# A change to a kernel

A Trainium2 kernel in Tile for eight cores. Each change is traced through the code before it is run; then its result is given, and at the end why.

## The inputs

From the reference program:

~~~python
D_MODEL = 1024
BATCH = 1
SEQ = 1024
DEPTH = 1
GRID_W = 64
CTX_LEN = 256
N_MIXERS = 2
N_MOD = 6
NORM_EPS = 1e-6
NA_HEADS = 16
NA_HEAD_DIM = D_MODEL // NA_HEADS
NA_WIN_H = 8
NA_WIN_W = 16
HY_FILTER_WIDTH = 64
HY_EMB_DIM = 33
HY_BANDS = (HY_EMB_DIM - 1) // 2
HY_SHORT_WIDTH = 3
HY_DECAY_TARGET = 1e-2
HY_SHORT_DECAY_PCT = 0.3
HY_LONG_DECAY_PCT = 1.5
D_FF = 2816
FFN_CONV_WIDTH = 3
kernel_name = 'hybrid_na_hyena_diffusion_block'
~~~

The reference program's inputs, by name, type and shape, before any split over the cores:

~~~text
x: bfloat16 [1, 1024, 1024]
c: bfloat16 [1, 1024]
ctx: bfloat16 [1, 256, 1024]
c_ctx: bfloat16 [1024]
l0_w_mod: bfloat16 [1024, 6144]
l0_b_mod: bfloat16 [6144]
l0_norm1: bfloat16 [1024]
l0_norm2: bfloat16 [1024]
l0_na_w_qkv: bfloat16 [1024, 3072]
l0_na_q_gain: bfloat16 [64]
l0_na_k_gain: bfloat16 [64]
l0_na_rpb: bfloat16 [16, 15, 31]
l0_na_w_o: bfloat16 [1024, 1024]
l0_ffn_w_up: bfloat16 [1024, 5632]
l0_ffn_conv_w: bfloat16 [3, 2816]
l0_ffn_conv_b: bfloat16 [2816]
l0_ffn_w_down: bfloat16 [2816, 1024]
l1_w_mod: bfloat16 [1024, 6144]
l1_b_mod: bfloat16 [6144]
l1_norm1: bfloat16 [1024]
l1_norm2: bfloat16 [1024]
l1_hy_w_in: bfloat16 [1024, 3072]
l1_hy_b_in: bfloat16 [3072]
l1_hy_short_w: bfloat16 [3, 3072]
l1_hy_short_b: bfloat16 [3072]
l1_hy_f_w1: bfloat16 [33, 64]
l1_hy_f_b1: bfloat16 [64]
l1_hy_f_w2: bfloat16 [64, 64]
l1_hy_f_b2: bfloat16 [64]
l1_hy_f_w3: bfloat16 [64, 64]
l1_hy_f_b3: bfloat16 [64]
l1_hy_f_wout: bfloat16 [64, 2048]
l1_hy_f_freq: bfloat16 [64]
l1_hy_d_bias: bfloat16 [1024]
l1_hy_w_out: bfloat16 [1024, 1024]
l1_hy_b_out: bfloat16 [1024]
l1_ffn_w_up: bfloat16 [1024, 5632]
l1_ffn_conv_w: bfloat16 [3, 2816]
l1_ffn_conv_b: bfloat16 [2816]
l1_ffn_w_down: bfloat16 [2816, 1024]
~~~

## The kernel

This version passes the check below.

~~~python
import numpy as np
import ml_dtypes
from concourse import act_sets, mybir
import concourse.bass as bass
from concourse.replica_groups import get_cc_xor_peer_info
F32 = mybir.dt.float32
BF = mybir.dt.bfloat16
H16 = mybir.dt.float16
ALU = mybir.AluOpType
AF = mybir.ActivationFunctionType
AX = mybir.AxisListType
ET = mybir.EngineType
G8 = [list(range(8))]
CORES = ("core_a", "core_b", "hbm")
D = 1024
KC0 = [0, 8, 24, 40]
NKC = [23, 31, 31, 24]
KR0 = [0, 4]
NKR = [11, 12]
MSK = {0: 0, 1: 1, 2: 1, 3: 2}
NEG = 1.0e30
EPS = 1e-6
def input_shard_spec():
    return {
        "c": (None, CORES),
        "c_ctx": (CORES,),
        "l0_w_mod": (CORES, None),
        "l0_na_rpb": (CORES, None, None),
        "l0_ffn_conv_w": (None, CORES),
        "l0_ffn_conv_b": (CORES,),
    }
def _masks():
    m = np.zeros((128, 6, 12 * 31), np.float32)
    for g in range(2):
        for q3, j in ((0, 0), (1, 1), (2, 3)):
            nk, nc_ = NKR[g], NKC[j]
            for p in range(128):
                qr = 8 * g + p // 16
                qc = 16 * j + p % 16
                r0 = min(max(qr - 4, 0), 8)
                c0 = min(max(qc - 8, 0), 48)
                kr = KR0[g] + np.arange(nk)
                kc = KC0[j] + np.arange(nc_)
                ok = ((kr >= r0) & (kr < r0 + 8))[:, None] & ((kc >= c0) & (kc < c0 + 16))[None, :]
                m[p, g * 3 + q3, : nk * nc_] = np.where(ok, 0.0, NEG).reshape(-1)
    return m.astype(ml_dtypes.bfloat16)
def kernel(tc, ins, outs):
    nc = tc.nc
    import contextlib
    with contextlib.ExitStack() as es:
        cp = es.enter_context(tc.tile_pool(name="const", bufs=1))
        wp = es.enter_context(tc.tile_pool(name="work", bufs=2))
        pp = es.enter_context(tc.tile_pool(name="psum", bufs=2, space=bass.MemoryType.PSUM))
        def T(shape, dt, name, tag=None):
            return cp.tile(shape, dt, name=name, tag=tag or name)
        es.enter_context(tc.manual_schedule(engines={ET.PE, ET.Activation, ET.DVE, ET.SP}))
        def mm_tile():
            return pp.tile([128, 512], F32, tag="mm", name="mm")
        def tpf_tile():
            return pp.tile([128, 512], F32, tag="tp", name="tpf")
        def tp_tile():
            return pp.tile([128, 1024], H16, tag="tp", name="tp")
        def s_tile():
            return pp.tile([128, 1024], F32, tag="S", name="S")
        DEP = mybir.DependencyInfo(mybir.DependencyClass.Sync, mybir.DependencyReason.DATA)
        def after(inst, other):
            tc.add_manual_dep(inst.ins, other.ins.name, DEP, reason="prefetch order")
        wm1 = T([128, 2048], BF, "wm1", "wm1")
        craw = T([128, 2], BF, "craw")
        nc.scalar.dma_start(out=wm1[:, 0:1024], in_=ins["l0_w_mod"][:, 0:1024])
        nc.scalar.dma_start(out=craw[:, 0:1], in_=ins["c"][0].unsqueeze(1))
        nc.scalar.dma_start(out=craw[:, 1:2], in_=ins["c_ctx"][:].unsqueeze(1))
        nc.scalar.dma_start(out=wm1[:, 1024:2048], in_=ins["l0_w_mod"][:, 1024:2048])
        NPAD = 155
        zt = T([1, 1240], BF, "zt")
        nc.vector.memset(zt[:, 0:NPAD], 0.0)
        nc.vector.memset(zt[:, NPAD + 930:1240], 0.0)
        tab = nc.dram_tensor("rpb_tab", [1, 1240], BF)
        pid = nc.sync.partition_id()
        xo = T([128, D], BF, "xo")
        for hf in range(2):
            nc.sync.dma_start(out=xo[hf * 64:(hf + 1) * 64, :], in_=ins["x"][0, bass.ds(pid * 64 + hf * 512, 64), :])
        wqkv = T([128, 8, 384], BF, "wqkv", "wqkv")
        wq_src = ins["l0_na_w_qkv"].rearrange("(k p) f -> p k f", p=128)
        def load_w(i):
            return nc.sync.dma_start(out=wqkv[:, :, i * 128:(i + 1) * 128], in_=wq_src[:, :, bass.ds(pid * 128 + i * 1024, 128)])
        load_w(1)
        idf_d = nc.inline_tensor(np.concatenate([np.eye(128), np.eye(128)[::-1]], axis=1).astype(np.float16), name="ident_h")
        idf = T([128, 256], H16, "idf")
        nc.sync.dma_start(out=idf[:], in_=idf_d[:])
        ident, flip = idf[:, 0:128], idf[:, 128:256]
        load_w(2)
        identb_d = nc.inline_tensor(np.eye(128).astype(ml_dtypes.bfloat16), name="ident_b")
        identb = T([128, 128], BF, "identb")
        nc.sync.dma_start(out=identb[:], in_=identb_d[:])
        vec = T([32, 128], BF, "vec")
        nc.sync.dma_start(out=vec[0:16, :], in_=ins["l0_b_mod"][0:2048].rearrange("(a b) -> a b", b=128))
        nc.sync.dma_start(out=vec[16:24, :], in_=ins["l0_norm1"][:].rearrange("(a b) -> a b", b=128))
        nc.sync.dma_start(out=vec[24:32, :], in_=ins["l0_norm2"][:].rearrange("(a b) -> a b", b=128))
        xc = T([32, D], BF, "xc")
        nc.sync.dma_start(out=xc[:], in_=ins["ctx"][0, bass.ds(pid * 32, 32), :])
        nc.sync.dma_start(out=zt[0:1, NPAD:NPAD + 930], in_=ins["l0_na_rpb"].rearrange("h a b -> (h a b)").unsqueeze(0))
        nc.sync.dma_start(out=tab[:, :], in_=zt[:])
        wz = T([128, 512], BF, "wz", "wdD")
        nc.vector.memset(wz[:], 0.0)
        wps = s_tile()
        def fill(n):
            for i in range(n):
                nc.tensor.matmul(wps[:, 0:512], wz[:, 0:128], wz[:], start=True, stop=True)
        fill(3)
        warm = T([128, 1], F32, "warm")
        nc.vector.memset(warm[:], 1.0)
        nc.scalar.add_instruction(mybir.InstLoadActFuncSet(name=nc.get_next_instruction_name(), act_func_set_id=[a.name for a in act_sets.SETS].index("natural_log_exp_and_others"), engine=ET.Activation, ins=[], outs=[]))
        nc.scalar.activation(warm[:], warm[:], AF.Ln)
        ones = T([128, 1], BF, "ones")
        nc.vector.memset(ones[:], 1.0)
        blk = T([128, 128], BF, "blk")
        nc.vector.memset(blk[:], 0.0)
        for h in range(2):
            nc.vector.memset(blk[64 * h:64 * h + 64, 64 * h:64 * h + 64], 1.0)
        mhalf = T([128, 1], F32, "mhalf")
        nc.vector.memset(mhalf[:], -0.5)
        epsc = T([128, 1], F32, "epsc")
        nc.vector.memset(epsc[:], EPS)
        gT32 = T([128, 14], F32, "gT32")
        nc.vector.memset(gT32[:], 0.0)
        vctx = T([128, 2, 2, 65], H16, "vctx")
        nc.vector.memset(vctx[:, :, :, 64:65], 1.0)
        V2 = T([128, 4, 4, 130], H16, "V2")
        nc.vector.memset(V2[:].rearrange("p i j (h d) -> p (i j h) d", d=65)[:, :, 64:65], 1.0)
        VW = T([128, 2, 4, 256], H16, "VW")
        for i in range(2):
            for j in range(4):
                nc.vector.memset(VW[:, i, j, 8 * NKC[j]:256], 0.0)
        Pst = [T([128, 640], H16, f"P{i}") for i in range(4)]
        for i in range(4):
            nc.vector.memset(Pst[i][:, 509:640], 0.0)
        Bt = {}
        Ball = T([128, 6660], BF, "Ball")
        bpos = 0
        for g in range(2):
            for q3, j in ((0, 0), (1, 1), (2, 3)):
                for h in range(2):
                    bw = 256 + NKR[g] * NKC[j]
                    Bt[g, q3, h] = Ball[:, bpos:bpos + bw]
                    bpos += bw
                    nc.vector.memset(Bt[g, q3, h][:, 0:256], 0.0)
        def rsqrt(out, in_, n):
            nc.scalar.activation(out, in_, AF.Ln, bias=epsc[0:out.shape[0], 0:1], scale=1.0 / n)
            nc.scalar.activation(out, out, AF.Exp, scale=-0.5)
        ss = T([128, 2], F32, "ss")
        sse = T([128, 1], F32, "sse")
        rstd = T([128, 2], F32, "rstd")
        ce = T([128, 2], F32, "ce")
        nc.scalar.activation(ce[:], craw[:], AF.Exp, scale=-1.0)
        nc.vector.tensor_scalar(ce[:], ce[:], 1.0, None, ALU.add)
        nc.vector.reciprocal(ce[:], ce[:])
        sc = T([128, 2], H16, "sc")
        nc.vector.tensor_tensor(sc[:], craw[:], ce[:], ALU.mult)
        fill(4)
        junk = wp.tile([128, D], BF, tag="w2", name="junk", bufs=4)
        nc.scalar.activation(junk[:, 0:512], xo[:, 0:512], AF.Square, accum_out=ss[:, 0:1])
        nc.vector.tensor_tensor_reduce(junk[:, 512:1024], xo[:, 512:1024], xo[:, 512:1024], 1.0 / D, EPS, ALU.mult, ALU.add, sse[:, 0:1])
        nc.scalar.activation(rstd[:, 0:1], ss[:, 0:1], AF.Ln, bias=sse[:, 0:1], scale=1.0 / D)
        nc.scalar.activation(rstd[:, 0:1], rstd[:, 0:1], AF.Exp, scale=-0.5)
        xh = wp.tile([128, D], H16, tag="w2", name="xh", bufs=4)
        mps = mm_tile()
        for ch in range(16):
            nc.tensor.matmul(mps[:, ch * 2:ch * 2 + 2], wm1[:, ch * 128:(ch + 1) * 128], sc[:], start=True, stop=True)
        m1 = T([128, 32], F32, "m1")
        m1all = T([128, 8, 32], F32, "m1all", "mall")
        hown = [T([128, 8, 64], H16, f"hown{i}") for i in range(2)] + [T([128, 8, 32], H16, "hown2")]
        hbig = T([128, 20 * 512], H16, "hbig", "big1")
        hall0 = [hbig[:, 2048 * e:2048 * e + 2048].rearrange("p (s f) -> p s f", s=8) for e in range(2)]
        hall = [hbig[:, 0:4096].rearrange("p (s f) -> p s f", s=8), hbig[:, 4096:8192].rearrange("p (s f) -> p s f", s=8),
                hbig[:, 8192:10240].rearrange("p (s f) -> p s f", s=8)]
        cm0 = tc.collective(replica_groups=G8, shared_outs=[m1all[:], hbig[:]], sems=5)
        cc0 = cm0.__enter__()
        def send_h(i):
            return cc0.remote_dma_broadcast_einops(hall[i], hown[i][:].rearrange("p k r -> p (k r)"), remote_sem=cc0.sems[i], repeat="R p f -> S p R f")
        def wait_h(i, n):
            cc0.wait_inc(cc0.sems[i], n, acquire=[hall[i]])
        m1done = nc.vector.tensor_copy(m1[:], mps[:, 0:32])
        n_m1 = cc0.remote_dma_broadcast_einops(m1all[:], m1[:], remote_sem=cc0.sems[3], repeat="R p f -> S p R f")
        tp = tp_tile()
        tpv = tp[:].rearrange("p (k r) -> p k r", k=8)
        n_h0 = []
        for e in range(2):
            nc.vector.tensor_scalar(xh[:, e * 512:e * 512 + 512], xo[:, e * 512:e * 512 + 512], rstd[:, 0:1], None, ALU.mult)
        for e in range(2):
            ks = slice(4 * e, 4 * e + 4)
            for k in range(4 * e, 4 * e + 4):
                nc.tensor.transpose(tp[:, k * 128:(k + 1) * 128], xh[:, k * 128:(k + 1) * 128], ident)
            nc.vector.tensor_copy(hown[0][:, ks, :], tpv[:, ks, 0:64])
            n_h0.append(cc0.remote_dma_broadcast_einops(hall0[e], hown[0][:, ks, :].rearrange("p k r -> p (k r)"), remote_sem=cc0.sems[(0, 4)[e]], repeat="R p f -> S p R f"))
        h1done = nc.vector.tensor_copy(hown[1][:], tpv[:, :, 64:128])
        n_h1 = send_h(1)
        cc0.wait_inc(cc0.sems[3], n_m1, acquire=[m1all[:]])
        m1s = T([128, 16, 2], F32, "m1s")
        nc.vector.tensor_reduce(m1s[:].rearrange("p k c -> p (k c)"), m1all[:].rearrange("p r f -> p f r"), AX.X, ALU.add)
        vps2 = pp.tile([128, 64], BF, tag="mm", name="vps2")
        nc.tensor.transpose(vps2[:, 0:32], vec[:], identb[0:32, 0:32])
        vecT = T([128, 32], F32, "vecT")
        nc.vector.tensor_copy(vecT[:], vps2[:, 0:32])
        xoT = T([128, 8, 128], BF, "xoT")
        xo_ps = pp.tile([128, 1024], BF, tag="tp", name="xops")
        for k in range(8):
            nc.tensor.transpose(xo_ps[:, k * 128:(k + 1) * 128], xo[:, k * 128:(k + 1) * 128], identb[:])
        N1, N2 = vecT[:, 16:24], vecT[:, 24:32]
        b1p = T([128, 8], F32, "b1p")
        nc.vector.tensor_scalar(b1p[:], vecT[:, 8:16], 1.0, None, ALU.add)
        after(load_w(0), h1done)
        TL = 480
        Tall = T([128, 2, TL], BF, "Tall")
        for h in range(2):
            nc.sync.dma_start(
                out=Tall[:, h, :],
                in_=bass.AP(tensor=tab, offset=NPAD + h * 465 - 132, ap=[[31, 8], [1, 16], [1, TL]]),
            )
        mk_d = nc.inline_tensor(_masks(), name="na_masks")
        mk = T([128, 6, 372], BF, "mk")
        nc.sync.dma_start(out=mk[:, 0:3, :], in_=mk_d[:, 0:3, :])
        gk = T([2, 128], BF, "gk")
        for i, nm in enumerate(("l0_na_q_gain", "l0_na_k_gain")):
            nc.sync.dma_start(out=gk[i:i + 1, :].rearrange("o (h d) -> o h d", h=2),
                              in_=ins[nm][:].unsqueeze(0).unsqueeze(0).broadcast_to([1, 2, 64]))
        cvr = T([4, 352], BF, "cvr")
        nc.sync.dma_start(out=cvr[0:3, :], in_=ins["l0_ffn_conv_w"][:, :])
        nc.sync.dma_start(out=cvr[3:4, :], in_=ins["l0_ffn_conv_b"][:].unsqueeze(0))
        identf_d = nc.inline_tensor(np.eye(64).astype(np.float32), name="ident_f")
        identf = T([64, 64], F32, "identf")
        nc.sync.dma_start(out=identf[:], in_=identf_d[:])
        A1 = T([128, 8, 2], F32, "A1")
        SH1 = T([128, 8, 2], H16, "SH1")
        nc.vector.tensor_tensor(A1[:], m1s[:, 8:16, :], b1p[:].unsqueeze(2).broadcast_to([128, 8, 2]), ALU.add)
        nc.vector.tensor_tensor(A1[:], A1[:], N1.unsqueeze(2).broadcast_to([128, 8, 2]), ALU.mult)
        nc.vector.tensor_tensor(SH1[:], m1s[:, 0:8, :], vecT[:, 0:8].unsqueeze(2).broadcast_to([128, 8, 2]), ALU.add)
        wx = T([128, 8, 384], H16, "wx")
        def scale_w(c, nact):
            cs = slice(c * 128, c * 128 + 128)
            for k in range(8):
                if k >= 8 - nact:
                    nc.scalar.activation(wx[:, k, cs], wqkv[:, k, cs], AF.Identity, scale=A1[:, k, 0:1])
                else:
                    nc.vector.tensor_scalar(wx[:, k, cs], wqkv[:, k, cs], A1[:, k, 0:1], None, ALU.mult)
        bcol = T([128, 4], F32, "bcol")
        def bias_cols(chunks):
            ps = mm_tile()
            for c in chunks:
                for k in range(8):
                    nc.tensor.matmul(ps[:, c:c + 1], wqkv[:, k, c * 128:(c + 1) * 128], SH1[:, k, 0:1], start=(k == 0), stop=(k == 7))
            nc.vector.tensor_copy(bcol[:, chunks[0]:chunks[-1] + 1], ps[:, chunks[0]:chunks[-1] + 1])
        Tn = T([128, 2, TL], BF, "Tn")
        fill(1)
        scale_w(1, 3)
        bias_cols([1])
        for e in range(2):
            cc0.wait_inc(cc0.sems[(0, 4)[e]], n_h0[e], acquire=[hall0[e]])
        qT = T([128, 2, 4, 8, 16], H16, "qT")
        kT = T([128, 1280], H16, "kT")
        qkd = {}
        ps_of, sum_of = {}, {}
        def proj(nm, i, mid=None):
            c = "qkv".index(nm)
            n = 512 if i < 2 else 256
            if nm == "v":
                ps = mm_tile()[:, 0:n]
            elif (nm, i) == ("q", 1):
                ps = mm_tile()[:, 0:n]
                sum_of[nm, i] = pp.tile([128, 512], F32, tag="tp", name="qs")[:, 0:n]
            else:
                S = s_tile()
                ps = S[:, 0:n]
                sum_of[nm, i] = S[:, 512:512 + n]
            ps_of[nm, i] = ps
            hv = hall[i].rearrange("p s (k r) -> p s k r", k=8)
            w = wx if i < 2 else wqkv
            for k in range(8):
                rhs = hall0[k // 4].rearrange("p s (k r) -> p s k r", k=4)[:, :, k % 4, :] if i == 0 else hv[:, :, k, :]
                nc.tensor.matmul(ps, w[:, k, c * 128:(c + 1) * 128], rhs, start=(k == 0), stop=(k == 7))
                if k == 4 and mid:
                    mid()
        def qk_sq(nm, i):
            c = "qkv".index(nm)
            ps = ps_of[nm, i]
            n = ps.shape[1]
            sq = wp.tile([128, 512], BF, tag="sq", name="sq", bufs=2)
            qkd["sq", nm, i] = sq
            if i < 2:
                return nc.scalar.activation(sq[:, 0:n], ps, AF.Square, bias=bcol[:, c:c + 1])
            return nc.scalar.activation(sq[:, 0:n], ps, AF.Square)
        def qk_sum(nm, i):
            n = 512 if i < 2 else 256
            nc.tensor.matmul(sum_of[nm, i], blk[:], qkd["sq", nm, i][:, 0:n], start=True, stop=True)
        def qk_rs(nm, i):
            n = 512 if i < 2 else 256
            rs = qkd["rs", nm, i] = wp.tile([128, 512], F32, tag="w2", name="rs", bufs=4)
            rsqrt(rs[:, 0:n], sum_of[nm, i], 64)
        def qk_fin(nm, i):
            qk_rs(nm, i)
            qk_ap(nm, i)
        def qk_ap(nm, i):
            c = "qkv".index(nm)
            ps = ps_of[nm, i]
            n = ps.shape[1]
            rs = qkd["rs", nm, i]
            if nm == "q":
                qn = wp.tile([128, 512], H16, tag="vt", name="qn", bufs=2)
                nc.vector.scalar_tensor_tensor(qn[:], ps, bcol[:, c:c + 1], rs[:], ALU.add, ALU.mult)
                qkd["q", i] = nc.vector.tensor_scalar(qT[:, i].rearrange("p j u v -> p u j v"), qn[:].rearrange("p (u j v) -> p u j v", u=8, j=4),
                                                      qkg[:, 0:1], None, ALU.mult)
            elif i < 2:
                qkd["k", i] = nc.vector.scalar_tensor_tensor(kT[:, i * 512:i * 512 + 512], ps, bcol[:, c:c + 1], rs[:], ALU.add, ALU.mult)
            else:
                qkd["k", i] = nc.vector.tensor_tensor(kT[:, 1024:1280], ps, rs[:, 0:256], ALU.mult)
        def v_ev(i):
            vt = qkd["v", i] = wp.tile([128, 512], H16, tag="vt", name="vt", bufs=2)
            if i < 2:
                nc.scalar.activation(vt[:], ps_of["v", i], AF.Identity, bias=bcol[:, 2:3])
                v3 = vt[:].rearrange("p (r c) -> p r c", c=64)
                for j in range(4):
                    nc.vector.tensor_copy(VW[:, i, j, 0:8 * NKC[j]].rearrange("p (r c) -> p r c", r=8), v3[:, :, KC0[j]:KC0[j] + NKC[j]])
            else:
                nc.scalar.copy(vt[:, 0:256], ps_of["v", i])
        def v_tp(i):
            tp = tp_tile()
            if i < 2:
                for ii in range(2):
                    for j in range(4):
                        b = (ii * 4 + j) * 128
                        nc.tensor.transpose(tp[:, b:b + 128], VW[:, i, j, 4 * ii * NKC[j]:4 * ii * NKC[j] + 128], ident)
                for ii in range(2):
                    nc.vector.tensor_copy(V2[:, 2 * i + ii].rearrange("p j (h d) -> p j h d", h=2)[:, :, :, 0:64],
                                          tp[:, ii * 512:ii * 512 + 512].rearrange("p (j h d) -> p j h d", j=4, h=2))
            else:
                for ci in range(2):
                    nc.tensor.transpose(tp[:, ci * 128:ci * 128 + 128], qkd["v", i][:, ci * 128:ci * 128 + 128], ident)
                nc.vector.tensor_copy(vctx[:, :, :, 0:64], tp[:, 0:256].rearrange("p (c h d) -> p c h d", c=2, h=2))
        def build_bias(g, part=((0, 0), (1, 1), (2, 3))):
            for q3, j in part:
                for h in range(2):
                    n = NKR[g] * NKC[j]
                    off = 132 + (KR0[g] - 8 * g) * 31 + (KC0[j] - 16 * j)
                    src = Tn[:, h, off:off + NKR[g] * 31].rearrange("p (a b) -> p a b", b=31)[:, :, 0:NKC[j]]
                    nc.vector.tensor_tensor(Bt[g, q3, h][:, 256:256 + n].rearrange("p (a b) -> p a b", b=NKC[j]),
                                            mk[:, g * 3 + q3, 0:n].rearrange("p (a b) -> p a b", b=NKC[j]), src, ALU.subtract)
        proj("k", 0)
        k0mm = qk_sq("k", 0)
        for i in (1,):
            after(nc.sync.dma_start(out=mk[:, 3 * i:3 * i + 3, :], in_=mk_d[:, 3 * i:3 * i + 3, :]), k0mm)
        scale_w(2, 3)
        bias_cols([2])
        proj("v", 0)
        nc.scalar.activation(junk[0:32, :], xc[:], AF.Square, accum_out=ss[0:32, 1:2])
        rsqrt(rstd[0:32, 1:2], ss[0:32, 1:2], D)
        xch = wp.tile([32, D], H16, tag="w2", name="xch", bufs=4)
        nc.vector.tensor_scalar(xch[:], xc[:], rstd[0:32, 1:2], None, ALU.mult)
        tpc = tp_tile()
        for k in range(8):
            nc.tensor.transpose(tpc[:, k * 32:(k + 1) * 32], xch[:, k * 128:(k + 1) * 128], ident[0:32, 0:32])
        hc = wp.tile([128, 8, 32], F32, tag="hc", name="hc", bufs=1)
        nc.vector.tensor_tensor(hc[:], tpc[:, 0:256].rearrange("p (k r) -> p k r", k=8), A1[:, :, 1:2].broadcast_to([128, 8, 32]), ALU.mult)
        hcdone = nc.vector.tensor_tensor(hown[2][:], hc[:], SH1[:, :, 1:2].broadcast_to([128, 8, 32]), ALU.add)
        n_h2 = send_h(2)
        wait_h(1, n_h1)
        wait_h(2, n_h2)
        cm0.__exit__(None, None, None)
        nc.vector.tensor_copy(xoT[:], xo_ps[:].rearrange("p (k r) -> p k r", k=8))
        qk_sum("k", 0)
        qk_rs("k", 0)
        scale_w(0, 3)
        qk_ap("k", 0)
        proj("k", 1)
        bias_cols([0])
        v_ev(0)
        for h in range(2):
            tS = pp.tile([128, 512], F32, tag="tp", name="tS")
            nc.tensor.matmul(tS[:, 0:TL], flip, Tall[:, h, :], start=True, stop=True)
            nc.scalar.copy(Tn[:, h, :], tS[:, 0:TL])
        build_bias(0)
        qk_sq("k", 1)
        def sum_k1():
            qk_sum("k", 1)
            qk_rs("k", 1)
        proj("q", 0, sum_k1)
        qk_sq("q", 0)
        gp = pp.tile([128, 64], BF, tag="mm", name="gp")
        nc.tensor.transpose(gp[:, 0:2], gk[:], identb[0:2, 0:2])
        for i in range(3):
            n = 128 if i < 2 else 96
            nc.tensor.transpose(gp[0:n, 2 + 4 * i:6 + 4 * i], cvr[:, i * 128:i * 128 + n], identb[0:4, 0:4])
        nc.vector.tensor_copy(gT32[:, 0:10], gp[:, 0:10])
        nc.vector.tensor_copy(gT32[0:96, 10:14], gp[0:96, 10:14])
        qkg = T([128, 1], F32, "qkg")
        nc.vector.tensor_tensor(qkg[:], gT32[:, 0:1], gT32[:, 1:2], ALU.mult)
        nc.vector.tensor_scalar(qkg[:], qkg[:], -0.125, None, ALU.mult)
        CW = gT32[:, 2:14].rearrange("p (t w) -> p t w", w=4)
        CB = CW[:, :, 3]
        qk_ap("k", 1)
        build_bias(1)
        v_tp(0)
        def sum_q0():
            qk_sum("q", 0)
            qk_rs("q", 0)
        proj("v", 1, sum_q0)
        proj("k", 2)
        v_ev(1)
        qk_ap("q", 0)
        qk_sq("k", 2)
        v_tp(1)
        qk_sum("k", 2)
        proj("q", 1)
        qk_fin("k", 2)
        qk_sq("q", 1)
        wm2 = T([128, 4096], BF, "wm2", "wm2")
        b2 = T([32, 128], BF, "b2")
        for i in range(2):
            after(nc.sync.dma_start(out=wm2[:, 2048 * i:2048 * i + 2048], in_=ins["l0_w_mod"][:, 2048 + 2048 * i:4096 + 2048 * i]), qkd["k", 0])
        nc.sync.dma_start(out=b2[:], in_=ins["l0_b_mod"][2048:6144].rearrange("(a b) -> a b", b=128))
        A2 = T([128, 8], F32, "A2")
        m2all = T([128, 8, 32], F32, "m2all", "mall")
        m2 = T([128, 32], F32, "m2")
        m2s = T([128, 32], F32, "m2s")
        b2T = T([128, 32], F32, "b2T")
        md = {}
        def mod2():
            mps = mm_tile()
            for ch in range(32):
                nc.tensor.matmul(mps[:, ch:ch + 1], wm2[:, ch * 128:(ch + 1) * 128], sc[:, 0:1], start=True, stop=True)
            md["m2"] = nc.vector.tensor_copy(m2[:], mps[:, 0:32])
            cc_wait(cc_send(m2all[:], m2[:], repeat="R p f -> S p R f"))
        def mod2_b():
            nc.vector.tensor_reduce(m2r[:], m2all[:].rearrange("p r f -> p f r"), AX.X, ALU.add)
            nc.gpsimd.tensor_tensor(m2s[:], m2r[:], b2T[:], ALU.add)
            nc.gpsimd.tensor_tensor(A2[:], m2s[:, 16:24], N2, ALU.mult)
            nc.gpsimd.tensor_copy(SH2h[:], SH2)
            nc.gpsimd.tensor_tensor(A2[:], A2[:], N2, ALU.add)
        m2r = T([128, 32], F32, "m2r")
        SH2h = T([128, 8], H16, "SH2h")
        def mod2_t():
            tpb = pp.tile([128, 1024], BF, tag="tp", name="tpb")
            nc.tensor.transpose(tpb[:, 0:32], b2[:], identb[0:32, 0:32])
            nc.vector.tensor_copy(b2T[:], tpb[:, 0:32])
        G1, SH2, G2 = m2s[:, 0:8], m2s[:, 8:16], m2s[:, 24:32]
        wo = T([128, 8, D], BF, "wo", "wo")
        wup = T([128, 8, 2, 352], BF, "wup")
        wdA = T([128, 3, 3, D], BF, "wdA", "big1")
        wdB = T([128, 3, 3, D], BF, "wdB")
        wdC = T([128, 3, D], BF, "wdC", "wqkv")
        wdD = T([128, 3, D], BF, "wdD", "wdD")
        wdn = [wdB[:, 0], wdB[:, 1], wdB[:, 2], wdD[:], wdA[:, 0], wdA[:, 1], wdA[:, 2], wdC[:]]
        def load_wo(i, dep):
            after(nc.sync.dma_start(out=wo[:, 4 * i:4 * i + 4, :], in_=ins["l0_na_w_o"].rearrange("(k p) f -> p k f", p=128)[:, 4 * i:4 * i + 4, :]), dep)
        def load_wup(dep):
            wu_src = ins["l0_ffn_w_up"].rearrange("(k p) f -> p k f", p=128)
            for i in range(2):
                for kk in range(0, 8, 4):
                    after(nc.sync.dma_start(out=wup[:, kk:kk + 4, i, :], in_=wu_src[:, kk:kk + 4, bass.ds(pid * 352 + i * 2816, 352)]), dep)
        def load_wdn(s, dep):
            after(nc.sync.dma_start(out=wdn[s][:, 0:2, :], in_=ins["l0_ffn_w_down"][s * 352:s * 352 + 256, :].rearrange("(t p) f -> p t f", p=128)), dep)
            after(nc.sync.dma_start(out=wdn[s][0:96, 2, :], in_=ins["l0_ffn_w_down"][s * 352 + 256:s * 352 + 352, :]), dep)
        kT3 = kT[:, 0:1024].rearrange("p (r c) -> p r c", c=64)
        CG = [(0, 0, 32), (0, 32, 32), (1, 0, 64)]
        oTs = [T([128, 8, n], H16, f"oTs{c}") for c, (g, o, n) in enumerate(CG)]
        oTr = [T([128, 8, n], H16, f"oTr{c}") for c, (g, o, n) in enumerate(CG)]
        units = [(g, j, h) for g in range(2) for j in range(4) for h in range(2)]
        st = {}
        def geo(u):
            g, j, h = units[u]
            nr, ncl = NKR[g], NKC[j]
            n = 256 + nr * ncl
            nb0 = min(nr, 256 // ncl)
            off = 256 - nb0 * ncl
            chunks = [(0, 128), (128, 128)]
            for i in range(3):
                chunks.append((256 + 4 * i * ncl, min(4, nr - 4 * i) * ncl))
            return g, j, h, nr, ncl, n, nb0, off, chunks
        def at_s(p, mid=None, pre=None):
            Ss = [s_tile(), s_tile()]
            for piece in range(3):
                for hh in range(2):
                    g, j, h, nr, ncl, n, nb0, off, chunks = geo(2 * p + hh)
                    S = Ss[hh]
                    hp = slice(64 * h, 64 * h + 64)
                    lhs = qT[hp, g, j, :, :].rearrange("p u v -> p (u v)")
                    if piece == 0:
                        nc.tensor.matmul(S[:, off:off + 256], lhs, kT[hp, 1024:1280], start=True, stop=True)
                    elif piece == 1:
                        nc.tensor.matmul(S[:, off + 256:512], lhs, kT3[hp, KR0[g]:KR0[g] + nb0, KC0[j]:KC0[j] + ncl], start=True, stop=True)
                    elif nr > nb0:
                        nc.tensor.matmul(S[:, 512:512 + (nr - nb0) * ncl], lhs, kT3[hp, KR0[g] + nb0:KR0[g] + nr, KC0[j]:KC0[j] + ncl], start=True, stop=True)
            if pre:
                pre()
            for hh in range(2):
                u = 2 * p + hh
                g, j, h, nr, ncl, n, nb0, off, chunks = geo(u)
                sb = wp.tile([128, 640], F32, tag="sb", name="sb", bufs=2)
                mx = wp.tile([128, 1], F32, tag="mx", name="mx", bufs=4)
                nc.vector.tensor_tensor_reduce(sb[:, 0:n], Ss[hh][:, off:off + n], Bt[g, MSK[j], h], 1.0, 3.0e38, ALU.add, ALU.min, mx[:])
                P = Pst[u % 4]
                st["exp", u] = nc.scalar.activation(P[:, 0:n], sb[:, 0:n], AF.Exp, bias=mx[:, 0:1], scale=-1.0)
                st[u] = P
                if hh == 0 and mid:
                    mid()
        def at_t(u):
            g, j, h, nr, ncl, n, nb0, off, chunks = geo(u)
            P = st[u]
            tp = tp_tile()
            for ci, (c0, w) in enumerate(chunks):
                nc.tensor.transpose(tp[:, ci * 128:(ci + 1) * 128], P[:, c0:c0 + 128], ident)
            nc.tensor.transpose(tp[:, 640:768], P[:, 0:128], ident)
            PT = wp.tile([128, 640], H16, tag="PT", name="PT", bufs=4)
            if u % 2 == 1:
                nc.scalar.copy(PT[:], tp[:, 0:640])
            else:
                nc.vector.tensor_copy(PT[:], tp[:, 0:640])
            st[u] = PT
        def at_v(u):
            g, j, h, nr, ncl, n, nb0, off, chunks = geo(u)
            PT = st[u]
            if h == 0:
                st["o", g, j] = tpf_tile() if u >= 14 else mm_tile()
            ops = st["o", g, j]
            o = ops[:, h * 65:(h + 1) * 65]
            for ci, (c0, w) in enumerate(chunks):
                rhs = vctx[:, ci, h, :] if ci < 2 else V2[0:w, KR0[g] // 4 + ci - 2, j, h * 65:(h + 1) * 65]
                nc.tensor.matmul(o, PT[0:w, ci * 128:(ci + 1) * 128], rhs, start=(ci == 0), stop=(ci == 4))
            if h == 1:
                o3 = ops[:, 0:130].rearrange("p (h d) -> p h d", h=2)
                rc = wp.tile([128, 2, 1], F32, tag="rc", name="rc")
                nc.vector.reciprocal(rc[:], o3[:, :, 64:65])
                on = wp.tile([128, 2, 64], H16, tag="on", name="on")
                nc.vector.tensor_tensor(on[:], o3[:, :, 0:64], rc[:].broadcast_to([128, 2, 64]), ALU.mult)
                st["on", g, j] = on
        def at_n(u):
            g, j, h = units[u]
            tp = pp.tile([128, 128], H16, tag="tp" if u >= 13 else "mm", name="tpn")
            nc.tensor.transpose(tp[:, 0:128], st["on", g, j][:].rearrange("p h d -> p (h d)"), ident)
            st["n", u // 2] = nc.scalar.copy(oTs[2 if g else j // 2][:, :, (16 * j if g else 16 * (j % 2)):][:, :, 0:16], tp[:, 0:128].rearrange("p (r c) -> p r c", c=16))
        ob = {}
        x1T = [T([128, 8, 64], F32, f"x1T{g}") for g in range(2)]
        h2 = [T([128, 8, n], H16, f"h2_{c}") for c, (g, o, n) in enumerate(CG)]
        h2t = T([128, 8192], H16, "h2t", "xin")
        h2v = [h2t[:, 2048 * c:2048 * c + 2048].rearrange("p (s k r) -> p s k r", s=8, k=8) for c in range(2)]
        h2e = h2t[:, 4096:8192].rearrange("p (e s k r) -> p e s k r", e=2, s=8, k=4)
        def h2rhs(c, k):
            return h2v[c][:, :, k, :] if c < 2 else h2e[:, k // 4, :, k % 4, :]
        def open_mid():
            ob["cm"] = tc.collective(replica_groups=G8, shared_outs=[m2all[:], oTr[0][:], oTr[1][:], oTr[2][:], h2t[:], gTr[0][:]], sems=9)
            ob["cc"] = ob["cm"].__enter__()
            ob["i"] = 0
        def cc_send(dst, src, **kw):
            sem = ob["cc"].sems[ob["i"]]
            ob["i"] += 1
            n = ob["cc"].remote_dma_broadcast_einops(dst, src, remote_sem=sem, **kw)
            return sem, n, dst
        def cc_wait(t):
            ob["cc"].wait_inc(t[0], t[1], acquire=[t[2]])
        def exchange_o(c):
            cc_wait(cc_send(oTr[c][:], oTs[c][:], rearrange="R P S F -> S P R F"))
        def oproj_a(c, half):
            g, o, n = CG[c]
            if half == 0:
                st["sq", c] = wp.tile([128, 8, n], BF, tag="w2", name="sq2", bufs=4)
                st["xA", c] = wp.tile([128, 8, n], F32, tag="w2", name="x1A", bufs=4)
            ps3 = mm_tile()[:, 0:4 * n].rearrange("p (j r) -> p j r", j=4)
            hs = slice(4 * half, 4 * half + 4)
            x1 = x1T[g][:, hs, o:o + n]
            for j in range(4):
                for s in range(8):
                    jj = 4 * half + j
                    nc.tensor.matmul(ps3[:, j, :], wo[:, s, jj * 128:(jj + 1) * 128], oTr[c][:, s, :], start=(s == 0), stop=(s == 7))
            gx = wp.tile([128, 4, n], F32, tag="gx", name="gx", bufs=1)
            nc.vector.tensor_tensor(gx[:], ps3, G1[:, hs].unsqueeze(2).broadcast_to([128, 4, n]), ALU.mult)
            eng = nc.gpsimd if c == 0 else nc.vector
            eng.tensor_tensor(x1, gx[:], xoT[:, hs, g * 64 + o:g * 64 + o + n], ALU.add)
            if c:
                oproj_q(c, half)
            nc.gpsimd.tensor_tensor(st["xA", c][:, hs, :], x1, A2[:, hs].unsqueeze(2).broadcast_to([128, 4, n]), ALU.mult)
        def oproj_q(c, half):
            g, o, n = CG[c]
            hs = slice(4 * half, 4 * half + 4)
            nc.scalar.activation(st["sq", c][:, hs, :], x1T[g][:, hs, o:o + n], AF.Square)
        def oproj_b(c):
            g, o, n = CG[c]
            pn = st["pn", c] = mm_tile()
            for j in range(8):
                nc.tensor.matmul(pn[0:n, 0:1], st["sq", c][:, j, :], ones[:], start=(j == 0), stop=(j == 7))
            r2 = st["r2", c] = wp.tile([64, 1], F32, tag="r2", name="r2")
            rsqrt(r2[0:n, :], pn[0:n, 0:1], D)
        def oproj_c(c):
            g, o, n = CG[c]
            nc.tensor.matmul(st["pn", c][:, 64:64 + n], st["r2", c][0:n, 0:1].broadcast_to([n, 128]), identf[0:n, 0:n], start=True, stop=True)
        def oproj_d(c):
            g, o, n = CG[c]
            pn = st["pn", c]
            xr = wp.tile([128, 8, n], H16, tag="w2", name="xr", bufs=4)
            w = 4 if c == 2 else 8
            sent = []
            for hf in range(8 // w):
                ks = slice(w * hf, w * hf + w)
                nc.vector.tensor_tensor(xr[:, ks, :], st["xA", c][:, ks, :], pn[:, 64:64 + n].unsqueeze(1).broadcast_to([128, w, n]), ALU.mult)
                st["h2", c] = nc.vector.tensor_tensor(h2[c][:, ks, :], xr[:, ks, :], SH2h[:, ks].unsqueeze(2).broadcast_to([128, w, n]), ALU.add)
                lo = 2048 * (c + hf)
                sent.append(cc_send(h2t[:, lo:lo + 2048].rearrange("p (s f) -> p s f", s=8), h2[c][:, ks, :].rearrange("p k r -> p (k r)"), repeat="R p f -> S p R f"))
            for t in sent:
                cc_wait(t)
        gT = [T([128, 3, 512], BF, f"gT{g}", ("mk", "gT1")[g]) for g in range(2)]
        gTr = [T([128, 8, 3, 64], BF, f"gTr{g}", f"wm{g + 1}") for g in range(2)]
        edge = T([128, 3, 4], F32, "edge")
        def clear_g():
            nc.vector.memset(edge[:], 0.0)
            for g in range(2):
                nc.vector.memset(gT[g][:, 2, :], 0.0)
        def up(g, t):
            for i in (1, 0):
                up_mm(2, t, i)
            return up_ev(g, t)
        def up_mm(c, t, i):
            n = 128 if t < 2 else 96
            if i == 1 and c != 1:
                if (c, t) == (0, 2):
                    st["up", t] = (mm_tile(), mm_tile())
                else:
                    S = s_tile()
                    st["up", t] = (S[:, 0:512], S[:, 512:1024])
            o = st["up", t][1 - i][0:n, :]
            if c < 2:
                o = o.rearrange("p (s r) -> p s r", r=64)[:, :, 32 * c:32 * c + 32]
            for k in range(8):
                nc.tensor.matmul(o, wup[:, k, i, t * 128:t * 128 + n], h2rhs(c, k), start=(k == 0), stop=(k == 7))
        def up_ev(g, t):
            n = 128 if t < 2 else 96
            pg, pa = (x[0:n, :] for x in st["up", t])
            tt = wp.tile([128, 512], F32, tag="w2", name="tt", bufs=4)
            tv = tt[0:n, :]
            first = nc.scalar.activation(tv, pg, AF.Identity, bias=CB[0:n, t:t + 1], scale=CW[0:n, t, 1:2])
            nc.vector.scalar_tensor_tensor(tv[:, 1:512], pg[:, 0:511], CW[0:n, t, 0:1], tv[:, 1:512], ALU.mult, ALU.add)
            nc.vector.scalar_tensor_tensor(tv[:, 0:511], pg[:, 1:512], CW[0:n, t, 2:3], tv[:, 0:511], ALU.mult, ALU.add)
            if g == 0:
                nc.vector.tensor_copy(edge[0:n, t, 0:1], tv[:, 511:512])
                nc.vector.tensor_copy(edge[0:n, t, 1:2], pa[:, 511:512])
                nc.vector.tensor_copy(edge[0:n, t, 2:3], pg[:, 511:512])
            else:
                nc.vector.scalar_tensor_tensor(tv[:, 0:1], edge[0:n, t, 2:3], CW[0:n, t, 0:1], tv[:, 0:1], ALU.mult, ALU.add)
            ge = wp.tile([128, 512], F32, tag="w2", name="ge", bufs=4)
            nc.scalar.activation(ge[0:n, :], tv, AF.Gelu)
            m = 511 if g == 0 else 512
            nc.vector.tensor_tensor(gT[g][0:n, t, 0:m], pa[:, 0:m], ge[0:n, 0:m], ALU.mult)
            return first
        def up_edge():
            pe = tpf_tile()
            for t in range(3):
                n = 128 if t < 2 else 96
                for k in range(8):
                    nc.tensor.matmul(pe[0:n, t:t + 1], wup[:, k, 1, t * 128:t * 128 + n], h2e[:, k // 4, 0, k % 4, 0:1], start=(k == 0), stop=(k == 7))
            nc.vector.tensor_copy(edge[:, 0:2, 3], pe[:, 0:2])
            nc.vector.tensor_copy(edge[0:96, 2, 3:4], pe[0:96, 2:3])
            e = wp.tile([128, 3], F32, tag="e", name="e")
            nc.vector.tensor_tensor(e[:], edge[:, :, 3], CW[:, :, 2], ALU.mult)
            nc.vector.tensor_tensor(e[:], e[:], edge[:, :, 0], ALU.add)
            e2 = wp.tile([128, 3], F32, tag="e2", name="e2")
            nc.scalar.activation(e2[:], e[:], AF.Gelu)
            nc.vector.tensor_tensor(gT[0][:, :, 511], e2[:], edge[:, :, 1], ALU.mult)
        def exchange_g(g):
            return cc_send(gTr[g][:], gT[g][:].rearrange("p t (s f) -> p t s f", s=8), rearrange="R P t S F -> S P R t F")
        fin = [T([64, D], BF, f"fin{g}", ("xo", "Tall")[g]) for g in range(2)]
        finr = [T([64, 8, D], BF, f"finr{g}", ("wo", "Ball")[g]) for g in range(2)]
        def down(g, parts):
            for j0, nj in parts:
                ps = mm_tile()
                ps3 = ps[:, 0:nj * 64].rearrange("p (j r) -> p j r", j=nj)
                for j in range(nj):
                    jj = j0 + j
                    for s in range(8):
                        for t in range(3):
                            n = 128 if t < 2 else 96
                            nc.tensor.matmul(ps3[:, j, :], wdn[s][0:n, t, jj * 128:(jj + 1) * 128], gTr[g][0:n, s, t, :],
                                             start=(s == 0 and t == 0), stop=(s == 7 and t == 2))
                    if j == min(1, nj - 2):
                        finish(KEEP[g, j0])
                ob = wp.tile([128, nj, 64], BF, tag="w2", name="ob", bufs=4)
                for j in range(nj):
                    jj = j0 + j
                    nc.vector.scalar_tensor_tensor(ob[:, j, :], ps3[:, j, :], G2[:, jj:jj + 1], x1T[g][:, jj, :], ALU.mult, ALU.add)
                pend.append((g, j0, nj, ob))
        KEEP = {(0, 0): 0, (0, 4): 0, (1, 0): 0, (1, 2): 0, (1, 4): 0, (1, 6): 0}
        pend = []
        finpos = [0, 0]
        waits = []
        fcc = {}
        def open_fin(n):
            fcc["cm"] = tc.collective(replica_groups=G8, shared_outs=[gTr[1][:], finr[0][:], finr[1][:]], sems=n)
            fcc["cc"] = fcc["cm"].__enter__()
            fcc["i"] = 0
            ob.update(cc=fcc["cc"], i=n - 1)
        def close_fin():
            while waits:
                drain()
            fcc["cm"].__exit__(None, None, None)
        def drain():
            g, c0, w, fr, rs, n = waits.pop(0)
            nc.sync.dma_start(out=outs[0][0, g * 512:(g + 1) * 512, c0:c0 + w].rearrange("(s p) d -> p s d", p=64), in_=fr)
        def finish(keep=0):
            if not pend:
                return
            g, j0, nj, ob = pend.pop()
            w = nj * 128
            tp = pp.tile([64, 1024], BF, tag="tp", name="tpo")
            for j in range(nj):
                nc.tensor.transpose(tp[:, j * 128:(j + 1) * 128], ob[:, j, :], identb[:])
            c0 = j0 * 128
            fs = fin[g][:, c0:c0 + w]
            nc.vector.tensor_copy(fs, tp[:, 0:w])
            ff = finr[g][:].rearrange("p s d -> p (s d)")[:, finpos[g]:finpos[g] + 8 * w]
            finpos[g] += 8 * w
            fr = ff.rearrange("p (s d) -> p s d", s=8)
            cc = fcc["cc"]
            rs = cc.sems[fcc["i"]]
            fcc["i"] += 1
            n = 0
            for arm in tc.SwitchCoreId([ET.Pool], n=128):
                r = arm.logical % 8
                to = get_cc_xor_peer_info(arm.logical, r)
                cc.remote_dma(fr[:, r, :], fs, remote_sem=rs, pid=to.peer_pid, routing_id=to.peer_routing_id, dma_engine_mask=to.peer_dma_mask)
                if r == 0:
                    n = sum(bin(get_cc_xor_peer_info(arm.logical + q, q).peer_dma_mask).count("1") for q in range(8))
                    cc.wait_inc(rs, n, acquire=[fr])
            waits.append((g, c0, w, fr, rs, n))
            while len(waits) > keep:
                drain()
        NP = len(units) // 2
        def attn_step(i):
            at_s(i, (lambda: at_n(2 * i - 5)) if i >= 3 else None, (lambda: oproj_b(0)) if i == 7 else None)
            if i == 4:
                exchange_o(0)
            if i == 6:
                exchange_o(1)
            if i >= 1:
                at_t(2 * i - 2)
                if i == 7:
                    oproj_c(0)
                    oproj_d(0)
                at_t(2 * i - 1)
            if i == 6:
                oproj_a(0, 1)
            if i >= 2:
                at_v(2 * i - 4)
                at_v(2 * i - 3)
            if i == 5:
                oproj_a(0, 0)
                oproj_q(0, 0)
            if i == 6:
                oproj_q(0, 1)
        open_mid()
        clear_g()
        for i in range(NP):
            attn_step(i)
            if i == 0:
                proj("v", 2)
                qk_sum("q", 1)
                v_ev(2)
                qk_rs("q", 1)
                load_wup(qkd["k", 1])
            if i == 1:
                v_tp(2)
                qk_ap("q", 1)
                mod2()
                load_wo(0, st["exp", 0])
            if i == 2:
                mod2_t()
                load_wo(1, st["exp", 4])
            if i == 3:
                mod2_b()
            if i == 5:
                load_wdn(0, st["exp", 10])
        at_t(14)
        oproj_a(1, 0)
        oproj_a(1, 1)
        at_t(15)
        at_n(11)
        at_v(12)
        at_v(13)
        oproj_b(1)
        at_v(14)
        at_v(15)
        up_mm(0, 0, 1)
        at_n(13)
        at_n(15)
        exchange_o(2)
        oproj_c(1)
        oproj_d(1)
        load_wdn(1, st["h2", 1])
        load_wdn(2, st["h2", 1])
        up_mm(0, 0, 0)
        up_mm(0, 1, 1)
        oproj_a(2, 0)
        oproj_a(2, 1)
        up_mm(0, 1, 0)
        oproj_b(2)
        up_mm(1, 0, 1)
        nc.scalar.activation(warm[:], warm[:], AF.Gelu)
        oproj_c(2)
        oproj_d(2)
        up_mm(1, 0, 0)
        for i in range(3, 8):
            load_wdn(i, st["h2", 2])
        up_ev(0, 0)
        for i in (1, 0):
            up_mm(1, 1, i)
        up_ev(0, 1)
        for g in range(2):
            after(nc.gpsimd.memset(finr[g][:].rearrange("p s d -> p (s d)").bitcast(F32), 0.0), st["h2", 2])
        for c in (0, 1):
            for i in (1, 0):
                up_mm(c, 2, i)
        up_ev(0, 2)
        up_edge()
        g0 = exchange_g(0)
        cc_wait(g0)
        ob["cm"].__exit__(None, None, None)
        open_fin(7)
        up(1, 0)
        up(1, 1)
        up(1, 2)
        g1 = exchange_g(1)
        cc_wait(g1)
        down(0, [(0, 4), (4, 4)])
        down(1, [(0, 2), (2, 2), (4, 2), (6, 2)])
        finish()
        close_fin()
~~~

## The check

Each version is built for the chip and then run in the instruction-level simulator with its race detector on. The run must end, and the outputs must be finite and agree with the reference within bounds. A version can fail by a data race, a semaphore race, a deadlock, NaN or inf, wrong values, a read of memory that it has not written, or a refusal by the build. The simulator fills memory that was never written with NaN and refuses most reads of bytes that still belong to an earlier tile. Tile gives a tile its slot at its first write; tiles of one tag take their slots in the order in which the code first writes them, while other ready work may be reordered; a deadlock over slots is found when the kernel is built.

## Change 1, to the kernel above

~~~diff
--- before.py
+++ after.py
@@ -89,7 +89,6 @@
         idf = T([128, 256], H16, "idf")
         nc.sync.dma_start(out=idf[:], in_=idf_d[:])
         ident, flip = idf[:, 0:128], idf[:, 128:256]
-        load_w(2)
         identb_d = nc.inline_tensor(np.eye(128).astype(ml_dtypes.bfloat16), name="ident_b")
         identb = T([128, 128], BF, "identb")
         nc.sync.dma_start(out=identb[:], in_=identb_d[:])
@@ -97,6 +96,7 @@
         nc.sync.dma_start(out=vec[0:16, :], in_=ins["l0_b_mod"][0:2048].rearrange("(a b) -> a b", b=128))
         nc.sync.dma_start(out=vec[16:24, :], in_=ins["l0_norm1"][:].rearrange("(a b) -> a b", b=128))
         nc.sync.dma_start(out=vec[24:32, :], in_=ins["l0_norm2"][:].rearrange("(a b) -> a b", b=128))
+        load_w(2)
         xc = T([32, D], BF, "xc")
         nc.sync.dma_start(out=xc[:], in_=ins["ctx"][0, bass.ds(pid * 32, 32), :])
         nc.sync.dma_start(out=zt[0:1, NPAD:NPAD + 930], in_=ins["l0_na_rpb"].rearrange("h a b -> (h a b)").unsqueeze(0))
@@ -180,6 +180,7 @@
             return cc0.remote_dma_broadcast_einops(hall[i], hown[i][:].rearrange("p k r -> p (k r)"), remote_sem=cc0.sems[i], repeat="R p f -> S p R f")
         def wait_h(i, n):
             cc0.wait_inc(cc0.sems[i], n, acquire=[hall[i]])
+        fill(4)
         m1done = nc.vector.tensor_copy(m1[:], mps[:, 0:32])
         n_m1 = cc0.remote_dma_broadcast_einops(m1all[:], m1[:], remote_sem=cc0.sems[3], repeat="R p f -> S p R f")
         tp = tp_tile()
@@ -191,24 +192,46 @@
             ks = slice(4 * e, 4 * e + 4)
             for k in range(4 * e, 4 * e + 4):
                 nc.tensor.transpose(tp[:, k * 128:(k + 1) * 128], xh[:, k * 128:(k + 1) * 128], ident)
+            if e == 0:
+                fill(1)
             nc.vector.tensor_copy(hown[0][:, ks, :], tpv[:, ks, 0:64])
             n_h0.append(cc0.remote_dma_broadcast_einops(hall0[e], hown[0][:, ks, :].rearrange("p k r -> p (k r)"), remote_sem=cc0.sems[(0, 4)[e]], repeat="R p f -> S p R f"))
-        h1done = nc.vector.tensor_copy(hown[1][:], tpv[:, :, 64:128])
-        n_h1 = send_h(1)
-        cc0.wait_inc(cc0.sems[3], n_m1, acquire=[m1all[:]])
-        m1s = T([128, 16, 2], F32, "m1s")
-        nc.vector.tensor_reduce(m1s[:].rearrange("p k c -> p (k c)"), m1all[:].rearrange("p r f -> p f r"), AX.X, ALU.add)
         vps2 = pp.tile([128, 64], BF, tag="mm", name="vps2")
         nc.tensor.transpose(vps2[:, 0:32], vec[:], identb[0:32, 0:32])
         vecT = T([128, 32], F32, "vecT")
         nc.vector.tensor_copy(vecT[:], vps2[:, 0:32])
+        N1, N2 = vecT[:, 16:24], vecT[:, 24:32]
+        b1p = T([128, 8], F32, "b1p")
+        nc.vector.tensor_scalar(b1p[:], vecT[:, 8:16], 1.0, None, ALU.add)
+        cc0.wait_inc(cc0.sems[3], n_m1, acquire=[m1all[:]])
+        m1s = T([128, 16, 2], F32, "m1s")
+        nc.vector.tensor_reduce(m1s[:].rearrange("p k c -> p (k c)"), m1all[:].rearrange("p r f -> p f r"), AX.X, ALU.add)
         xoT = T([128, 8, 128], BF, "xoT")
         xo_ps = pp.tile([128, 1024], BF, tag="tp", name="xops")
         for k in range(8):
             nc.tensor.transpose(xo_ps[:, k * 128:(k + 1) * 128], xo[:, k * 128:(k + 1) * 128], identb[:])
-        N1, N2 = vecT[:, 16:24], vecT[:, 24:32]
-        b1p = T([128, 8], F32, "b1p")
-        nc.vector.tensor_scalar(b1p[:], vecT[:, 8:16], 1.0, None, ALU.add)
+        A1 = T([128, 8, 2], F32, "A1")
+        SH1 = T([128, 8, 2], H16, "SH1")
+        nc.vector.tensor_tensor(A1[:], m1s[:, 8:16, :], b1p[:].unsqueeze(2).broadcast_to([128, 8, 2]), ALU.add)
+        nc.vector.tensor_tensor(A1[:], A1[:], N1.unsqueeze(2).broadcast_to([128, 8, 2]), ALU.mult)
+        nc.vector.tensor_tensor(SH1[:], m1s[:, 0:8, :], vecT[:, 0:8].unsqueeze(2).broadcast_to([128, 8, 2]), ALU.add)
+        h1done = nc.vector.tensor_copy(hown[1][:], tpv[:, :, 64:128])
+        n_h1 = send_h(1)
+        wx = T([128, 8, 384], H16, "wx")
+        def scale_w(c, nact):
+            cs = slice(c * 128, c * 128 + 128)
+            for k in range(8):
+                if k >= 8 - nact:
+                    nc.scalar.activation(wx[:, k, cs], wqkv[:, k, cs], AF.Identity, scale=A1[:, k, 0:1])
+                else:
+                    nc.vector.tensor_scalar(wx[:, k, cs], wqkv[:, k, cs], A1[:, k, 0:1], None, ALU.mult)
+        bcol = T([128, 4], F32, "bcol")
+        def bias_cols(chunks):
+            ps = mm_tile()
+            for c in chunks:
+                for k in range(8):
+                    nc.tensor.matmul(ps[:, c:c + 1], wqkv[:, k, c * 128:(c + 1) * 128], SH1[:, k, 0:1], start=(k == 0), stop=(k == 7))
+            nc.vector.tensor_copy(bcol[:, chunks[0]:chunks[-1] + 1], ps[:, chunks[0]:chunks[-1] + 1])
         after(load_w(0), h1done)
         TL = 480
         Tall = T([128, 2, TL], BF, "Tall")
@@ -230,26 +253,6 @@
         identf_d = nc.inline_tensor(np.eye(64).astype(np.float32), name="ident_f")
         identf = T([64, 64], F32, "identf")
         nc.sync.dma_start(out=identf[:], in_=identf_d[:])
-        A1 = T([128, 8, 2], F32, "A1")
-        SH1 = T([128, 8, 2], H16, "SH1")
-        nc.vector.tensor_tensor(A1[:], m1s[:, 8:16, :], b1p[:].unsqueeze(2).broadcast_to([128, 8, 2]), ALU.add)
-        nc.vector.tensor_tensor(A1[:], A1[:], N1.unsqueeze(2).broadcast_to([128, 8, 2]), ALU.mult)
-        nc.vector.tensor_tensor(SH1[:], m1s[:, 0:8, :], vecT[:, 0:8].unsqueeze(2).broadcast_to([128, 8, 2]), ALU.add)
-        wx = T([128, 8, 384], H16, "wx")
-        def scale_w(c, nact):
-            cs = slice(c * 128, c * 128 + 128)
-            for k in range(8):
-                if k >= 8 - nact:
-                    nc.scalar.activation(wx[:, k, cs], wqkv[:, k, cs], AF.Identity, scale=A1[:, k, 0:1])
-                else:
-                    nc.vector.tensor_scalar(wx[:, k, cs], wqkv[:, k, cs], A1[:, k, 0:1], None, ALU.mult)
-        bcol = T([128, 4], F32, "bcol")
-        def bias_cols(chunks):
-            ps = mm_tile()
-            for c in chunks:
-                for k in range(8):
-                    nc.tensor.matmul(ps[:, c:c + 1], wqkv[:, k, c * 128:(c + 1) * 128], SH1[:, k, 0:1], start=(k == 0), stop=(k == 7))
-            nc.vector.tensor_copy(bcol[:, chunks[0]:chunks[-1] + 1], ps[:, chunks[0]:chunks[-1] + 1])
         Tn = T([128, 2, TL], BF, "Tn")
         fill(1)
         scale_w(1, 3)
@@ -344,15 +347,20 @@
                     src = Tn[:, h, off:off + NKR[g] * 31].rearrange("p (a b) -> p a b", b=31)[:, :, 0:NKC[j]]
                     nc.vector.tensor_tensor(Bt[g, q3, h][:, 256:256 + n].rearrange("p (a b) -> p a b", b=NKC[j]),
                                             mk[:, g * 3 + q3, 0:n].rearrange("p (a b) -> p a b", b=NKC[j]), src, ALU.subtract)
+        scale_w(2, 3)
         proj("k", 0)
         k0mm = qk_sq("k", 0)
         for i in (1,):
             after(nc.sync.dma_start(out=mk[:, 3 * i:3 * i + 3, :], in_=mk_d[:, 3 * i:3 * i + 3, :]), k0mm)
-        scale_w(2, 3)
         bias_cols([2])
         proj("v", 0)
         nc.scalar.activation(junk[0:32, :], xc[:], AF.Square, accum_out=ss[0:32, 1:2])
         rsqrt(rstd[0:32, 1:2], ss[0:32, 1:2], D)
+        qk_sum("k", 0)
+        qk_rs("k", 0)
+        qk_ap("k", 0)
+        wait_h(1, n_h1)
+        proj("k", 1)
         xch = wp.tile([32, D], H16, tag="w2", name="xch", bufs=4)
         nc.vector.tensor_scalar(xch[:], xc[:], rstd[0:32, 1:2], None, ALU.mult)
         tpc = tp_tile()
@@ -362,15 +370,10 @@
         nc.vector.tensor_tensor(hc[:], tpc[:, 0:256].rearrange("p (k r) -> p k r", k=8), A1[:, :, 1:2].broadcast_to([128, 8, 32]), ALU.mult)
         hcdone = nc.vector.tensor_tensor(hown[2][:], hc[:], SH1[:, :, 1:2].broadcast_to([128, 8, 32]), ALU.add)
         n_h2 = send_h(2)
-        wait_h(1, n_h1)
         wait_h(2, n_h2)
         cm0.__exit__(None, None, None)
         nc.vector.tensor_copy(xoT[:], xo_ps[:].rearrange("p (k r) -> p k r", k=8))
-        qk_sum("k", 0)
-        qk_rs("k", 0)
         scale_w(0, 3)
-        qk_ap("k", 0)
-        proj("k", 1)
         bias_cols([0])
         v_ev(0)
         for h in range(2):
~~~

### Trace

1. Hunks in order.
 - `load_w(2)` moves below the three `vec` loads (SP queue, `wqkv[:, :, 256:384]`).
 - `fill(4)` is added before `m1done` (PE, `wps`, tag S).
 - `fill(1)` follows the e=0 transposes. `vps2`/`vecT`/`b1p` move ahead of the sem-3 wait. `A1`/`SH1` and the `wx`/`bcol` definitions move up. `h1done` and `send_h(1)` go below them.
 - The old `A1` block is deleted.
 - `scale_w(2, 3)` goes ahead of `proj("k", 0)`. `qk_sum`/`qk_rs`/`qk_ap("k", 0)`, `wait_h(1)` and `proj("k", 1)` go ahead of `xch`.
 - The old positions are deleted; `scale_w(0, 3)` now follows `proj("k", 1)`.

2. Does any moved name lose its writer? `b1p` and `N1` read `vecT`, written by `tensor_copy(vecT[:], vps2...)` just above. `A1` reads `m1s`, reduced after `wait_inc(cc0.sems[3], ...)`. `scale_w` is defined before its first call, `scale_w(1, 3)`. `after(load_w(0), h1done)` still follows `h1done`. Every name has its writer first.

3. Added fills. `wps[:, 0:512]` with `wz` already zeroed writes 128x512 fp32, one bank, `start=True, stop=True`. PE neighbours are the `mps` matmuls (tag mm) and transposes into `tp`, which use other banks. Nothing reads `wps`, and the later `fill(1)` still ends its use before `proj("k", 1)` takes an S slot. PSUM totals 2+2+4 = 8 banks, unchanged.

4. Tag mm by hand: mps slot 0, vps2 slot 1; bias 1 takes slot 0 after `m1done`; bias 2 takes slot 1 after the `vecT` copy; v0 takes slot 0 after the first `bcol` copy; bias 0 takes slot 1 after the second. `gp` later needs slot 0, freed by `v_ev(0)`, which precedes it. No cycle.

5. Tag tp: `tp` in one bank, `xops` in the other, `tpc` in the first again. `h1done`, the last reader of `tp`, is now traced after the `xops` transposes. Could it be overtaken by `tpc`? `tpc` is written after `proj("k", 1)`, and the slot release waits for `h1done`. `h1done` needs only DVE order up to `SH1` and the sem-3 wait, nothing from `tpc`. `tS` for h=0 takes `tpc`'s bank after the `hc` product, still above it. The e=1 transposes beside the e=0 copy share a tile and are serialized by Tile's same-bank tracking.

6. Tag S: wps, k0, then k1 in wps's slot, then q0 in k0's. k0 is last read by `qk_ap("k", 0)`, now earlier. `qk_sum` writes columns 512:1024, the other bank of k0. This closes.

7. Tag w2, four slots: junk 0, xh 1, rs k0 2, xch 3 (before: xch 2, rs k0 3). rs k1 takes slot 1, freed by the transposes of `xh`. rs q0 takes slot 0; junk's final use, the `xc` Square on ACT, precedes `qk_rs("k", 0)`. The next users find rs k0 and xch consumed. The exchange of positions changes no reader.

8. Do the collectives deadlock? Traced order: send m1, two h0 sends, wait sem 3, send h1, wait h0 twice, wait h1, send h2, wait h2. Every core sends m1 before waiting for it. The h1 send needs `h1done`, which needs m1 from all cores, already sent. `wait_h(1)` needs h1 from all cores, none of whom needs h2 first. `hown[2]` needs `tpc` on PE after `proj("k", 1)`, which needs h1 only. No cross-core cycle.

9. Semaphores: indices 0, 4, 1, 2 and 3 each have one send and one wait with its own count. All waits precede `cm0.__exit__`. `proj("k", 1)` reads `hall[1]` = `hbig[:, 4096:8192]` behind its acquire; h2 lands in 8192:10240, disjoint.

10. SP: `load_w(0)` now waits longer, and `Tall`, `mk`, `gk` queue behind it. Does `h1done` need any of them? It needs `vec`, `identb`, `idf`, `xo`, all issued earlier, so SP does not close a loop. `scale_w(2)` needs `load_w(2)`, also earlier.

11. `proj("k", 1)` reads `wx` chunk 1, written by `scale_w(1, 3)`; `qk_ap("k", 0)` reads `bcol[:, 1:2]` from `bias_cols([1])`. `proj("v", 0)` reads chunk 2, scaled earlier still. `scale_w(0)` still precedes `proj("q", 0)`. The arithmetic is the same, and no new operand kind appears.

12. Weighing: no fault was found. The riskiest new access is `proj("k", 1)` reading `hall[1]` while the collective is open; `wait_h(1, n_h1)` directly above it closes that. A pass is forecast.

Verdict before the run: it passes the check (chance of passing: 88 in 100).

### Result

The version passed the check.

## Why change 1 passed

A near version failed with a data race:

~~~text
concourse.bass_interp.WorkerRaceCondition: Worker process crashed during simulation: 2 (exit code 1), 3 (exit code 1), 4 (exit code 1), 5 (exit code 1), 6 (exit code 1), 7 (exit code 1), 8 (exit code 1)
Worker 2 raised bass_rust.RaceCondition: Multi-core race on hbig_231: prior op issued by core 1, current op issued by core 1 (detected on core 1)
READ(hbig_231) without proper synchronization with prior op WRITE(hbig_231) that updates collective_1_88 to 2, but this READ only waited on collective_1_88 >= 0.
[cut]
~~~

From that version to this one:

~~~diff
--- before.py
+++ after.py
@@ -360,4 +360,5 @@
         qk_rs("k", 0)
         qk_ap("k", 0)
+        wait_h(1, n_h1)
         proj("k", 1)
         xch = wp.tile([32, D], H16, tag="w2", name="xch", bufs=4)
@@ -370,5 +371,4 @@
         hcdone = nc.vector.tensor_tensor(hown[2][:], hc[:], SH1[:, :, 1:2].broadcast_to([128, 8, 32]), ALU.add)
         n_h2 = send_h(2)
-        wait_h(1, n_h1)
         wait_h(2, n_h2)
         cm0.__exit__(None, None, None)
~~~

The place most easily broken is the moved `proj("k", 1)`. Its matmuls read `hall[1]`, which is `hbig[:, 4096:8192]`, and the peers fill that through `send_h(1)`, which counts on `cc0.sems[1]`.

The `wait_inc` here executes nothing by itself. It declares the coming count, and this core's later reads and writes of the buffers in `acquire=` wait for it. So its place in the code decides which reads are guarded. Here `wait_h(1, n_h1)` stands directly above `proj("k", 1)`, and every matmul that reads `hall[1]` waits for the full `n_h1`.

The near version differs only in that line: there it stands after `send_h(2)`, below `proj("k", 1)`. Its message names a READ of `hbig_231` that "only waited on collective_1_88 >= 0" while the prior WRITE "updates collective_1_88 to 2". A wait of 0 fits a read traced before the declaration of that semaphore's count. The message gives the buffer but no instruction. The pair is a `proj("k", 1)` matmul and a sender's write of `hall[1]`, since those matmuls are the only reads of `hall[1]` above the near version's `wait_h(1, n_h1)`.

In the kernel before the change, both waits and `cm0.__exit__` preceded `proj("k", 1)`. The deciding rule comes from the settled behaviour of `wait_inc`; the message agrees. The result on a chip: not run.

The trace in hindsight. The forecast was right, and steps 9 and 12 reached the cause: `proj("k", 1)` reads `hall[1]` "behind its acquire". The near version's race confirms that this wait is what matters.

Step 8's "wait sem 3, send h1, wait h0 twice, wait h1" treats the waits as points in one sequence. They hold accesses to the acquired buffers, and the sends here wait for their data. The absence of a cycle stands.

Step 6's "k1 in wps's slot, then q0 in k0's" holds, since `proj("v", 0)` uses `mm_tile()` and no other S tile intervenes. One slip is in step 1: `h1done` and `send_h(1)` stand below `A1`/`SH1` but above the `wx`/`bcol` definitions. Those definitions emit no instruction there, so nothing turns on it. 

The pass settles the doubts about slots, load order and deadlock for the simulator.

To carry over. When a reader of a collective's destination is moved earlier, check that the `wait_inc` acquiring that destination is still traced above it, because only later accesses are held for the count.
